# A change to a kernel

A Trainium2 kernel in raw Bass. Each change is traced through the code before it is run; then its result is given, and at the end why.

## The inputs

From the reference program:

~~~python
D_MODEL = 1024
BATCH = 1
SEQ = 512
DEPTH = 2
HEAD_DIM = 64
A_HEADS = 8
A_KV_HEADS = 2
B_HEADS = 8
B_KV_HEADS = 2
IDX_HEADS = 8
IDX_DIM = 64
WINDOW = 128
BLOCK = 128
TOPK_MAX = 256
ROPE_THETA = 10000.0
D_FF = ((-(-8 * D_MODEL // 3)) + 255) // 256 * 256
ALPHA = (2.0 * DEPTH) ** 0.25
BETA = (8.0 * DEPTH) ** -0.25
A_Q = A_HEADS * HEAD_DIM
A_KV = A_KV_HEADS * HEAD_DIM
B_Q = B_HEADS * HEAD_DIM
B_KV = B_KV_HEADS * HEAD_DIM
I_Q = IDX_HEADS * IDX_DIM
I_K = IDX_DIM
I_W = IDX_HEADS
_PIECES = [A_Q, A_KV, A_KV, B_Q, B_KV, B_KV, I_Q, I_K]
SPLITS = [int(v) for v in np.cumsum(_PIECES)]
D_IN = SPLITS[-1] + I_W
kernel_name = "hybrid_swa_sink_dsa_deepnorm_adaln"
_drawn_inputs = setup_inputs
def setup_inputs(seed: int = 0) -> dict:
    key = jax.random.key(seed)
    ks = jax.random.split(key, 20)
    f32 = jnp.float32
    nrm = lambda k, shape, s: jax.random.normal(k, shape, f32) * s
    x = nrm(ks[0], (BATCH, SEQ, D_MODEL), 1.0)
    c = nrm(ks[1], (BATCH, D_MODEL), 1.0)
    offset = jax.random.randint(ks[2], (BATCH, 1), 0, 1024, dtype=jnp.int32)
    positions = offset + jnp.arange(SEQ, dtype=jnp.int32)[None, :]
    w_ada = nrm(ks[3], (DEPTH, D_MODEL, 6 * D_MODEL), 0.5 * D_MODEL ** -0.5)
    b_ada = nrm(ks[4], (DEPTH, 6 * D_MODEL), 0.01)
    col_scale = np.ones((D_IN,), np.float32)
    col_scale[SPLITS[1]:SPLITS[2]] = BETA
    col_scale[SPLITS[4]:SPLITS[5]] = BETA
    w_in = nrm(ks[5], (DEPTH, D_MODEL, D_IN), D_MODEL ** -0.5) * jnp.asarray(col_scale)
    attn_sinks = nrm(ks[6], (DEPTH, A_HEADS), 1.0)
    g_a = 1.0 + nrm(ks[7], (DEPTH, A_Q), 0.02)
    g_b = 1.0 + nrm(ks[8], (DEPTH, B_Q), 0.02)
    w_o = nrm(ks[9], (DEPTH, A_Q + B_Q, D_MODEL), BETA * (A_Q + B_Q) ** -0.5)
    ln1_g = 1.0 + nrm(ks[10], (DEPTH, D_MODEL), 0.02)
    ln1_b = nrm(ks[11], (DEPTH, D_MODEL), 0.02)
    w_gate = nrm(ks[12], (DEPTH, D_MODEL, D_FF), D_MODEL ** -0.5)
    w_up = nrm(ks[13], (DEPTH, D_MODEL, D_FF), D_MODEL ** -0.5)
    w_down = nrm(ks[14], (DEPTH, D_FF, D_MODEL), BETA * D_FF ** -0.5)
    ln2_g = 1.0 + nrm(ks[15], (DEPTH, D_MODEL), 0.02)
    ln2_b = nrm(ks[16], (DEPTH, D_MODEL), 0.02)
    return {"x": x, "c": c, "positions": positions, "w_ada": w_ada, "b_ada": b_ada,
            "w_in": w_in, "attn_sinks": attn_sinks, "g_a": g_a, "g_b": g_b, "w_o": w_o,
            "ln1_g": ln1_g, "ln1_b": ln1_b, "w_gate": w_gate, "w_up": w_up, "w_down": w_down,
            "ln2_g": ln2_g, "ln2_b": ln2_b}
def setup_inputs(seed=0):
    import zlib
    import numpy as np
    out = dict(_drawn_inputs(seed))
    spreads = {}
    factors = {'attn_sinks': 4.013, 'g_a': 6.032, 'g_b': 5.72}
    for name, (base, spread) in spreads.items():
        noise = np.random.default_rng([zlib.crc32(name.encode()), seed]).standard_normal(out[name].shape)
        drawn = base * np.exp(spread * noise) if base else spread * noise
        out[name] = __import__('jax').numpy.asarray(drawn.astype(out[name].dtype))
    for name, factor in factors.items():
        out[name] = (out[name] * factor).astype(out[name].dtype)
    return out
~~~

## The kernel

This version passes the check below. Parts that the changes do not touch are left out, as marked.

~~~python
from contextlib import ExitStack
import numpy as np
import concourse.bass as bass
from concourse import mybir
F32 = mybir.dt.float32
F32R = mybir.dt.float32r
I32 = mybir.dt.int32
ALU = mybir.AluOpType
ACT = mybir.ActivationFunctionType
P = 128
D_MODEL, SEQ, DEPTH = 1024, 512, 2
HD = 64
HEADS = 8
KV_HEADS = 2
PAIRS = HEADS // KV_HEADS
TOPK = min(256, SEQ // 4)
D_FF = ((-(-8 * D_MODEL // 3)) + 255) // 256 * 256
ALPHA = (2.0 * DEPTH) ** 0.25
LN_EPS, RMS_EPS = 1e-5, 1e-6
ROPE_THETA = 10000.0
T = SEQ // P
KD = D_MODEL // P
HALF = D_MODEL // 2
FC = D_FF // P
FG = (12, FC - 12)
PW = 1024
CW = (512, 328, 512, 256, 512)
CK = (2, 2, 2, 4, 2)
CP = tuple(KD // k for k in CK)
C0P = tuple(sum(CP[:c]) for c in range(5))
WO_P = sum(CP)
GU_P = (WO_P + 8, WO_P + 8 + 2 * FG[0] + FG[0])
DN_P = (GU_P[0] + 2 * FG[0], GU_P[1] + 2 * FG[1])
NP = DN_P[1] + FG[1]
RING = 4
assert NP % RING == 0 and NP == 92 and D_MODEL == 1024 and SEQ == 512
PHASES = [(C0P[c], CP[c]) for c in range(5)] + [(WO_P, 4), (WO_P + 4, 4)]
for _g in range(2):
    PHASES += [(DN_P[_g], FG[_g] // 2), (DN_P[_g] + FG[_g] // 2, FG[_g] // 2)]
WO0, WO1, DN00, DN01, DN10, DN11 = range(5, 11)
BANKS = {0: 0, 1: 4, 2: 0, 3: 0, WO0: 0, WO1: 4, DN00: 0, DN01: 4, DN10: 4, DN11: 0}
GU_BANK = (4, 0)
UNITS = [("A", t) for t in range(T)] + [("B", 0), ("B", 1), ("B", 3), ("B", 2)]
IDX_TILES = (3, 2, 1)
WO0_ORDER = (0, 3, 1, 2)
SC_AT = (None, 0, 256, 640)
SC_W = 1152
# ... lines 48 to 53 stand in the diff
LAG_T, LAG_V = 3, 5
LAG_NORM, LAG_ROOT, LAG_SCALE, LAG_Y, LAG_SPLIT = 6, 7, 8, 11, 12
QB_FRONT = 3
QB_STEPS = (None,) * QB_FRONT + (1,) + tuple(4 + 5 * n // 2 for n in range((T - 1) * CP[4]))
ROPE_AT = tuple(QB_STEPS[CP[4] * t + CP[4] - 1] + 2 for t in range(T))
QB_AT = (9, 21, 30, 45)
ASIDE = range(2 * KD + 4, 3 * KD)
WO_AT = (42, 47, 52, 57)
GATE_AT = 63
GAIN_AT = (39, 44, 49, 54, 58, 60, 62, 64)
AFFINE_AT = (4, 8, 18, 28)
EARLY_ROUNDS = 2
INDEX_ROUNDS = 3
ROUNDS_AT = {1: [5 * n // 2 for n in range(TOPK // 8 - EARLY_ROUNDS)],
             2: [8, 12, 16, 19, 24, 26, 29] + [39, 41, 43, 46, 48, 50, 52],
             3: [1 + 13 * n // 4 for n in range(TOPK // 8 - EARLY_ROUNDS - INDEX_ROUNDS)]}
ROUND_TILES = {i: [t for t in IDX_TILES if i in ROUNDS_AT[t]] for i in range(64)}
MASKS_AT = {36: (1,), 41: (3,), 54: (2,)}
SH1, SC1, SH2, SC2, GT1, GT2 = range(6)
ADA_ORDER = ((0, SH1), (0, SC1), (0, SH2), (0, GT1), (0, SC2), (1, SH1), (1, SC1), (1, SH2), (1, SC2),
             (0, GT2), (1, GT1), (1, GT2))
ADA_COLUMNS = 8
SUM_FIRST = ((1, 3, 5, 7), (8, 9, 10))
VECTOR_FIRST = ((0, 2, 4, 6), (11, 12, 13, 14, 15))
MOD_WIDE = (P, 64)
TAKEN = -3.3e38
CUT = -3.1e38
NEG = -1.0e38
def keys_of(unit):
    kind, t = unit
    lo = max(t - 1, 0) * P if kind == "A" else 0
    return lo, (t + 1) * P
def build_trunk(nc, x, c_col, positions, inv_freq, weights, w_ada, b_ada, b_gate, ln_col, ln_row, sinks, g_col, out):
    with ExitStack() as ctx:
        def sb(name, shape, dt=F32, on=ctx):
            return on.enter_context(nc.sbuf_tensor(name, shape, dt))
        def sem(name):
            return ctx.enter_context(nc.semaphore(name))
        bank = [ctx.enter_context(nc.psum_tensor(f"bank{i}", [P, 512], F32)) for i in range(8)]
        w_raw = sb("w_raw", [P, RING, PW])
        w_hi = sb("w_hi", [P, RING, PW], F32R)
        w_lo = sb("w_lo", [P, RING, PW], F32R)
        xs = sb("xs", [P, T, D_MODEL])
        hT_hi = sb("hT_hi", [P, KD, SEQ], F32R)
        hT_lo = sb("hT_lo", [P, KD, SEQ], F32R)
        scratch = sb("scratch", [P, PW])
        ada_w = sb("ada_w", [P, RING, PW])
        ada_acc = sb("ada_acc", [P, 2, PW])
        gt_row = sb("gt_row", [P, D_MODEL])
        g_row = sb("g_row", [P, D_MODEL])
        b_row = sb("b_row", [P, D_MODEL])
        ident = sb("ident", [P, P])
        ones = sb("ones", [P, P])
# ... lines 107 to 181 left out
        proj_evac = sem("proj_evac")
# ... lines 183 to 227 left out
        mod_taken = sem("mod_taken")
# ... lines 229 to 279 left out
        def at_evac(l, c, t):
            return at_chunk(l, c, t) - T
# ... lines 282 to 297 left out
        def s_bank(n):
            return bank[3 + n % 2] if n < QB_FREE else bank[(QB_BANK, 3, 4)[(n - QB_FREE) % 3]]
# ... lines 300 to 358 left out
        def _(pool):
# ... lines 360 to 376 left out
            def rope(l, c, t):
                pool.wait_ge(proj_evac, at_evac(l, c, t))
# ... lines 379 to 385 left out
            def rope_keys(l, t):
                pool.wait_ge(proj_evac, at_evac(l, 3, t))
# ... lines 388 to 511 left out
        def _(pe):
# ... lines 513 to 533 left out
            def reduce_mod(g, b):
                pe.wait_ge(ada_used, ring_place((g + 1) * KD))
                if g == 2:
                    pe.wait_ge(aside_summed, 4)
                for k in range(KD):
                    m = pe.matmul(bank[b][:, k:k + 1], ada_acc[:, g % 2, k * P:(k + 1) * P], ones[:, 0:1],
                                  start=True, stop=True)
                m.then_inc(mod_reduced, 1)
# ... lines 542 to 677 left out
                        if pair == 0 and j == 1:
                            transpose_x(2 * l, T - 1, 4)
            def project(l, c, j0, j1):
                def wait_tile(t):
                    if c == 1:
                        pe.wait_ge(h_scaled_dve, scaled_dve(2 * l, T - 1))
                        pe.wait_ge(h_scaled_act, at_tile(2 * l, T - 1))
                    else:
                        if l == 0:
                            pe.wait_ge(rotated, at_roped(l, 0, t))
                        else:
                            pe.wait_ge(proj_evac, at_evac(l, 0, t))
                accumulate(l, c, j0, j1, hT_hi, hT_lo, CK[c], CW[c], wait_tile)
            def finish_queries(l, t):
                p0, n = PHASES[2]
                rows = slice(t * P, (t + 1) * P)
                for j in range(2, n):
                    if t == 0:
                        wait_piece(l, p0 + j)
                    s = slot(l, p0 + j)
                    for kk in range(CK[2]):
                        k = j * CK[2] + kk
                        cols = slice(kk * CW[2], (kk + 1) * CW[2])
                        m = split_product(bank[BANKS[2] + t][:], hT_hi[:, k, rows], hT_lo[:, k, rows],
                                          w_hi[:, s, cols], w_lo[:, s, cols], False, k == KD - 1)
                    if t == T - 1:
                        m.then_inc(piece_used, 1)
                if t < T - 1:
                    m.then_inc(tile_done, 1)
            def project_keys(l, j, tiles):
                p = PHASES[3][0] + j
                s = slot(l, p)
                for t in tiles:
                    if t == 0:
                        wait_piece(l, p)
                    if j == 0:
                        pe.wait_ge(proj_evac, at_evac(l, 2, t))
                    rows = slice(t * P, (t + 1) * P)
                    for kk in range(CK[3]):
                        k = j * CK[3] + kk
                        cols = slice(kk * CW[3], (kk + 1) * CW[3])
                        m = split_product(bank[BANKS[3] + t][:, 0:CW[3]], hT_hi[:, k, rows], hT_lo[:, k, rows],
                                          w_hi[:, s, cols], w_lo[:, s, cols], k == 0, k == KD - 1)
                    if t == T - 1:
                        m.then_inc(piece_used, 1)
                    elif j == CP[3] - 1:
                        m.then_inc(tile_done, 1)
            def wait_bank2(l, before):
                kind, n = before
                if kind == "y":
                    pe.wait_ge(yT_hi, at_unit(l, n))
                    pe.wait_ge(yT_lo, at_unit(l, n))
                elif kind == "qb":
                    pe.wait_ge(qk_ready, at_chunk(l, 4, n))
                else:
                    pe.wait_ge(proj_evac, at_evac(l, 3, T - 1))
                    if l == 0:
                        pe.wait_ge(mod_taken, 3)
            def transpose_q(l, c, t, before=None):
                pe.wait_ge(roped, at_roped(l, c, t))
                if c == 0:
                    pe.wait_ge(proj_evac, at_evac(l, 1, t))
                elif c == 2:
                    pe.wait_ge(idx_acc, 24 * (l + 1))
                    if t == T - 1:
                        pe.wait_ge(qk_ready, at_chunk(l, 2, 0))
                else:
                    wait_bank2(l, before)
                for j in range(4):
                    m = pe.transpose(bank[qk_bank(c, t)][:, j * P:(j + 1) * P],
                                     pq[:, (c // 2) % 2, t, j * P:(j + 1) * P], ident[:])
                m.then_inc(qk_transposed, 1)
            def transpose_keys(l, c, t):
                pe.wait_ge(keys_roped, at_roped(l, c, t))
                if t == 0:
                    if c == 1:
                        pe.wait_ge(qk_ready, at_chunk(l, 0, 1))
                    else:
                        pe.wait_ge(proj_evac, at_evac(l, 3, 0))
                for j, b in enumerate((4, 5) if c == 1 else (0,)):
                    m = pe.transpose(bank[b][:, t * P:(t + 1) * P], pk[:, t, j * P:(j + 1) * P], ident[:])
                m.then_inc(qk_transposed, 1)
            def index_scores(l, i, h0, h1):
                t = IDX_TILES[i]
                for h in range(h0, h1):
                    n = 24 * l + 8 * i + h
                    if i == 0 and h < 3:
                        pe.wait_ge(qk_ready, at_chunk(l, 1, 0))
                    elif i == 0 and h == 3:
                        pe.wait_ge(qk_ready, at_chunk(l, 1, T - 1))
                    else:
                        pe.wait_ge(idx_acc, n - 3)
                    g = 64 * (h % 2)
                    pe.matmul(index_bank(h)[:, 0:(t + 1) * P], qT[g:g + HD, 0, h // 2, t * P:(t + 1) * P],
                              kiT[g:g + HD, 0:(t + 1) * P], start=True, stop=True).then_inc(idx_scored, 1)
            def pair_scores(l, u, h):
                t = UNITS[u][1]
                n = 8 * u + h
                pe.wait_ge(masked, at_head(l, u, h) - 2)
                if h == 0:
                    pe.wait_ge(qk_ready, at_chunk(l, 4, t))
                for i in range(2):
                    half = slice(i * HD, (i + 1) * HD)
                    pe.matmul(s_bank(n + i)[:, 0:(t + 1) * P], qT[half, 0, h // 2, t * P:(t + 1) * P],
                              kT[half, 0, i, 0:(t + 1) * P], start=True, stop=True).then_inc(scored, 1)
            def head_scores(l, u, h):
                kind, t = UNITS[u]
                lo, hi = keys_of(UNITS[u])
                n = 8 * u + h
                if n < 2:
                    pe.wait_ge(qk_ready, at_chunk(l, 3, T - 1))
                    pe.wait_ge(proj_evac, at_evac(l, 3, T - 1))
                else:
# ... lines 791 to 796 stand in the diff
                    pe.wait_ge(keys_zeroed, 2 * (l + 1))
                a = int(kind == "A")
                pe.matmul(s_bank(n)[:, 0:hi - lo], qT[:, a, h // 2, t * P:(t + 1) * P],
                          kT[:, a, h % 2, lo:hi], start=True, stop=True).then_inc(scored, 1)
            def transpose_p(l, u, h):
                lo, hi = keys_of(UNITS[u])
                pe.wait_ge(probs, at_head(l, u, h))
                if before := back(u, h, 2):
                    wait_pT(pe, l, *before)
                n = 8 * u + h
                for b in range((hi - lo) // P):
                    m = pe.transpose(bank[6 + h % 2][:, b * P:(b + 1) * P],
                                     prob[:, n % P_RING, b * P:(b + 1) * P], ident[:])
                m.then_inc(p_transposed, 1)
            def head_values(l, u, h):
                kind, t = UNITS[u]
                lo, hi = keys_of(UNITS[u])
                wait_pT(pe, l, u, h)
                if h == 0:
                    if u >= 2:
                        pe.wait_ge(y_ready, at_unit(l, u - 2))
                    else:
                        pe.wait_ge(proj_evac, at_evac(l, 3, T - 1))
                v = v_a if kind == "A" else v_b
                g = 64 * (h % 2)
                nb = (hi - lo) // P
                w = P if h < HEADS - 1 else HD
                for b in range(nb):
                    m = pe.matmul(bank[u % 2][:, h * HD:h * HD + w], pT[:, h % PT_RING, b * P:(b + 1) * P],
                                  v[:, lo // P + b, g:g + w], start=b == 0, stop=b == nb - 1)
                m.then_inc(av_done, 1)
            def transpose_y(l, u, before):
                pe.wait_ge(y_ready, at_unit(l, u))
                wait_bank2(l, before)
                for j in range(4):
                    m = pe.transpose(bank[2][:, j * P:(j + 1) * P], y[:, u % 2, j * P:(j + 1) * P], ident[:])
                m.then_inc(y_transposed, 1)
            def project_qb(l, t, j):
                p = PHASES[4][0] + j
                if t == 0:
                    wait_piece(l, p)
                if j == 0 and t > 0:
                    pe.wait_ge(proj_evac, at_evac(l, 4, t - 1))
                rows = slice(t * P, (t + 1) * P)
                s = slot(l, p)
                for kk in range(CK[4]):
                    k = j * CK[4] + kk
                    cols = slice(kk * CW[4], (kk + 1) * CW[4])
                    m = split_product(bank[QB_BANK][:], hT_hi[:, k, rows], hT_lo[:, k, rows],
                                      w_hi[:, s, cols], w_lo[:, s, cols], k == 0, k == KD - 1)
                if t == T - 1:
                    m.then_inc(piece_used, 1)
                elif j == CP[4] - 1:
                    m.then_inc(tile_done, 1)
            def out_first(l, t):
                p0, n = PHASES[WO0]
                pe.wait_ge(yT_lo, at_unit(l, UNITS.index(("B", t))))
                if t < 2:
                    pe.wait_ge(y_squared, at_unit(l, 6 + t))
                elif t == 3:
                    pe.wait_ge(masked, at_head(l, 7, 7))
                rows = slice(t * P, (t + 1) * P)
                for j in range(n):
                    if t == WO0_ORDER[0]:
                        wait_piece(l, p0 + j)
                    s = slot(l, p0 + j)
                    for kk in range(2):
                        k = 2 * j + kk
                        cols = slice(kk * 512, (kk + 1) * 512)
                        m = split_product(bank[t][:], hT_hi[:, k, rows], hT_lo[:, k, rows],
                                          w_hi[:, s, cols], w_lo[:, s, cols], k == 0, k == KD - 1)
                    if t == WO0_ORDER[-1]:
                        m.then_inc(piece_used, 1)
                if t != WO0_ORDER[-1]:
                    m.then_inc(tile_done, 1)
# ... lines 872 to 877 stand in the diff
                        pair_scores(l, i // 8, i % 8)
                    if 0 <= i - LAG_T < 64:
                        transpose_p(l, (i - LAG_T) // 8, (i - LAG_T) % 8)
                    if i in QB_STEPS:
                        project_qb(l, QB_STEPS.index(i) // CP[4], QB_STEPS.index(i) % CP[4])
                    if 0 <= i - LAG_V < 64:
                        head_values(l, (i - LAG_V) // 8, (i - LAG_V) % 8)
                    if i == 64 + LAG_V:
                        pe.wait_ge(masked, at_head(l, 7, 7))
                        spread_gate(l, 0, 4)
                    if i - 64 - LAG_V in (0, 1):
                        out_first(l, WO0_ORDER[i - 64 - LAG_V])
                    if i in QB_AT:
                        transpose_q(l, 4, QB_AT.index(i), in_bank2)
                        in_bank2 = ("qb", QB_AT.index(i))
                    if (i - LAG_Y) % 8 == 7 and i > LAG_Y:
                        transpose_y(l, (i - LAG_Y) // 8, in_bank2)
                        in_bank2 = ("y", (i - LAG_Y) // 8)
            def gate_up(l, g):
                s0 = slot(l, GU_P[g])
                b0 = GU_BANK[g]
                def first_product(j, half):
                    cols = slice(half * 256, (half + 1) * 256)
                    dst = bank[b0 + j][:, cols]
                    s = (s0 + j) % RING
                    def product_of(w_part, h_part, first=False, last=False):
                        for k in range(KD):
                            m = pe.matmul(dst, w_part[:, s, k * P:(k + 1) * P], h_part[:, k, cols],
                                          start=first and k == 0, stop=last and k == KD - 1)
                        return m
                    if half == 0:
                        pe.wait_ge(gate_read if j % 2 == 0 else gu_ready, gu_before(l, g) + j // 2 + 1)
                        pe.wait_ge(z_done, at_z(l, WO1, j))
                        pe.wait_ge(hi_ready, converted(l, GU_P[g] + j))
                    if j == 0:
                        pe.wait_ge(h_hi, at_tile(2 * l + 1, 2 * half + 1))
                    product_of(w_hi, hT_hi, first=True)
                    if j == 0:
                        pe.wait_ge(lo_ready, converted(l, GU_P[g]))
                        product_of(w_lo, hT_hi)
                        pe.wait_ge(h_lo, at_tile(2 * l + 1, 2 * half + 1))
                        return product_of(w_hi, hT_lo, last=True)
                    product_of(w_hi, hT_lo)
                    pe.wait_ge(lo_ready, converted(l, GU_P[g] + j))
                    return product_of(w_lo, hT_hi, last=True)
                def wait_turn(j, i):
                    pe.wait_ge(hi_ready, i * 4 + converted(l, GU_P[g] + j))
                    pe.wait_ge(lo_ready, i * 4 + converted(l, GU_P[g] + j))
                    pe.wait_ge(gate_read if j % 2 == 0 else gu_ready, i * 2 + (gu_before(l, g) + j // 2 + 1))
                def product(j, cols):
                    s = (s0 + j) % RING
                    for k in range(KD):
                        w = slice(k * P, (k + 1) * P)
# ... lines 931 to 957 left out
            def down(l, g, half):
# ... lines 959 to 963 left out
                def wait_tile(t):
                    if q == DN00 and t == 0:
                        pe.wait_ge(h_scaled_dve, scaled_dve(2 * l + 1, T - 1))
                        pe.wait_ge(h_scaled_act, at_tile(2 * l + 1, T - 1))
                        pe.wait_ge(z_done, at_z(l, WO0, T - 1))
                    elif q == DN00 and t == T - 1:
                        pe.wait_ge(mod_taken, ADA_COLUMNS)
                    elif q in (DN01, DN11) and t == 0:
                        pe.wait_ge(gt_taken, 2 * l + 2)
                        pe.wait_ge(gu_ready, gu_before(l, g) + FG[g] + 2)
                        pe.wait_ge(gate_read, gu_before(l, g) + FG[g] + 2)
                    elif q == DN10:
                        pe.wait_ge(z_done, at_z(l, DN01, t))
                if q == DN00:
                    accumulate(l, q, 0, 2, gu_hi, gu_lo, 2, 512, wait_tile, wait_rows)
                    pe.wait_ge(gu_ready, gu_before(l, g) + FG[g] + 2)
                    pe.wait_ge(gate_read, gu_before(l, g) + FG[g] + 2)
                    spread_gate(l, 1, 4)
                if not last:
                    accumulate(l, q, 2 if q == DN00 else 0, PHASES[q][1], gu_hi, gu_lo, 2, 512, wait_tile, wait_rows)
                    return
                accumulate(l, q, 0, PHASES[q][1] - 4, gu_hi, gu_lo, 2, 512, wait_tile)
                for t in range(T):
                    finish_tile(l, q, t, gu_hi, gu_lo, wait_tile)
                    if l + 1 < DEPTH and t > 0:
                        transpose_x(2 * l + 2, t - 1, 4)
            pe.wait_ge(consts, 4)
            pe.wait_ge(ada_scaled, 2)
            keep_clock(11)
            first_mod(0, True, True)
            first_mod(0, False, False)
            keep_clock(6)
            first_mod(1, False, True)
            first_mod(1, True, False)
            pe.wait_ge(rope_table, 2)
            transpose_x(0, 0, 4)
            pe.wait_ge(mod_taken, 2)
            transpose_x(0, 1, 4)
            for l in range(DEPTH):
                project_first(l)
                project(l, 1, 0, 4)
                project(l, 2, 0, 1)
                for t in range(T):
                    transpose_q(l, 0, t)
                project(l, 2, 1, 2)
                for t in range(T):
                    transpose_keys(l, 1, t)
                for t in range(T):
                    index_scores(l, t // 2, 4 * (t % 2), 4 * (t % 2) + 4)
                    finish_queries(l, t)
                index_scores(l, 2, 0, 4)
                project_keys(l, 0, (0, 1))
                index_scores(l, 2, 4, 8)
                project_keys(l, 0, (2, 3))
                project_keys(l, 1, range(T))
                for t in range(T):
# ... lines 1020 to 1028 stand in the diff
                attention(l)
                def wait_wo1(t):
                    if t == 0:
                        pe.wait_ge(gt_taken, 2 * l + 1)
                        pe.wait_ge(masked, at_head(l, 7, 7))
                        wait_pT(pe, l, 7, 6)
                        wait_pT(pe, l, 7, 7)
                    if l == 0 and t == 3:
                        pe.wait_ge(mod_taken, 4)
                out_first(l, WO0_ORDER[2])
                pe.wait_ge(masked, at_head(l, 7, 7))
                wait_pT(pe, l, 7, 6)
                wait_pT(pe, l, 7, 7)
                out_first(l, WO0_ORDER[3])
                if l == 0:
                    reduce_mod(4, 7)
                for t in range(T):
                    finish_tile(l, WO1, t, hT_hi, hT_lo, wait_wo1)
                    if t == 0:
                        pe.wait_ge(z_done, at_z(l, WO0, T - 1))
                    else:
                        transpose_x(2 * l + 1, t - 1, 0)
                for g in range(2):
                    gate_up(l, g)
                    down(l, g, 0)
                    down(l, g, 1)
        @block.scalar
        def _(act):
            conv = [0]
            def convert(l, upto):
                while conv[0] < min(l * NP + upto, DEPTH * NP):
                    p = conv[0]
                    if WO_P <= p % NP < WO_P + 8:
                        act.wait_ge(weight_gained, 8 * l + p % NP - WO_P + 1)
                    else:
                        act.wait_ge(raw_in[p % RING], 16 * (p // RING + 1))
                    act.wait_ge(piece_used, p + 1)
                    nc.scalar.activation(w_hi[:, p % RING, :], w_raw[:, p % RING, :], ACT.Copy).then_inc(hi_ready, 1)
                    conv[0] += 1
            def build_h(stage, t, b0, upto):
                act.wait_ge(coef_ready, stage + 1)
                act.wait_ge(x_transposed, at_tile(stage, t))
                parts_free(act, stage, t)
                if t == 0 and stage % 2 == 1:
                    act.wait_ge(yT_lo, at_unit(stage // 2, 7))
                    act.wait_ge(gt_taken, 2 * (stage // 2) + 1)
                elif t == 0 and stage > 0:
                    act.wait_ge(gt_taken, stage)
                for k in range(dve_chunks(stage, t), KD):
                    m = nc.scalar.activation(h_part(stage, t)[:, k * P:(k + 1) * P],
                                             bank[b0 + 2 * (t % 2) + k // 4][:, (k % 4) * P:(k % 4 + 1) * P],
                                             ACT.Identity, scale=hcoef[:, stage, 0, k:k + 1],
                                             bias=hcoef[:, stage, 1, k:k + 1])
                m.then_inc(h_scaled_act, 1)
# ... lines 1083 to 1088 left out
            def evacuate(l, c, t):
                wait_phase(act, l, c, t)
                src = bank[QB_BANK if c == 4 else BANKS[c] + t]
                if c in (0, 2, 4):
# ... lines 1093 to 1098 left out
                    nc.scalar.activation(pq[:, (c // 2) % 2, t, :], src[:], ACT.Copy).then_inc(proj_evac, 1)
                elif c == 1:
# ... lines 1101 to 1107 left out
                    nc.scalar.activation(wi[:, t, :], src[:, HD + 2 * P:HD + 2 * P + HEADS], ACT.Copy,
                                         scale=HEADS ** -0.5 * HD ** -0.5).then_inc(proj_evac, 1)
                else:
# ... lines 1111 to 1113 left out
                    nc.scalar.activation(v_a[:, t, P:P + HD], src[:, P:P + HD], ACT.Copy).then_inc(proj_evac, 1)
# ... lines 1115 to 1288 left out
        def _(dve):
# ... lines 1290 to 1345 left out
            def take_mod(g, b):
                dve.wait_ge(mod_reduced, columns_to(g))
                if g == 0:
                    for k in (0, 4):
                        m = nc.vector.tensor_tensor(mod[:, g, k:k + 4], bank[2 + k // 4][:, 0:4 * P:P],
                                                    modb[:, g, k:k + 4], ALU.add)
                else:
                    sums = bank[b][:, 0:64 * KD:64] if g == 1 else bank[b][:, 0:KD]
                    m = nc.vector.tensor_tensor(mod[:, g, :], sums, modb[:, g, :], ALU.add)
                m.then_inc(mod_taken, 1)
                dve.wait_ge(mod_taken, columns_to(g))
# ... lines 1357 to 1390 left out
            def rope(l, c, t):
                dve.wait_ge(proj_evac, at_evac(l, c, t))
# ... lines 1393 to 1569 left out
                    if t == 2:
                        convert_next(4)
                    split_h(stage, t)
            def affine(stage, t):
                dve.wait_ge(row_in, 32 * stage)
                dve.wait_ge(x_transposed, at_tile(stage, t))
                step(nc.vector.tensor_tensor(xs[:, t, :], xs[:, t, :], g_row[:], ALU.mult))
                nc.vector.tensor_tensor(xs[:, t, :], xs[:, t, :], b_row[:], ALU.add).then_inc(affine_done, 1)
                dve.wait_ge(affine_done, at_tile(stage - 1, t))
            def rope_tables():
                two_pi = 2.0 * np.pi
                c1 = np.float32(np.round(two_pi * 2 ** 8) / 2 ** 8)
                c2 = np.float32(np.round((two_pi - float(c1)) * 2 ** 20) / 2 ** 20)
                c3 = np.float32(two_pi - float(c1) - float(c2))
                magic = 1.5 * 2 ** 23
                pos_f = top8[:, 0, 0:T]
                step(nc.vector.tensor_copy(pos_f, angles[:, 0, 32:36].bitcast(I32)))
                ang = angles[:, 0, 64:192]
                for t in range(T):
                    m = nc.vector.tensor_scalar(ang[:, t * 32:(t + 1) * 32], angles[:, 0, 0:32],
                                                pos_f[:, t:t + 1], None, ALU.mult)
                step(m)
                turns = bank[4][:, P:3 * P]
                nc.vector.tensor_scalar(turns[:, 0:128], ang, 1.0 / two_pi, None, ALU.mult)
                step(nc.vector.tensor_scalar(turns[:, 128:256], ang, 1.0 / two_pi, 0.25, ALU.mult, ALU.add))
                step(nc.vector.tensor_scalar(turns, turns, magic, None, ALU.add))
                step(nc.vector.tensor_scalar(turns, turns, -magic, None, ALU.add))
                r = angles[:, 1, 0:256]
                for i in range(2):
                    m = nc.vector.scalar_tensor_tensor(out=r[:, i * 128:(i + 1) * 128],
                                                       in0=turns[:, i * 128:(i + 1) * 128], scalar=-float(c1),
                                                       in1=ang, op0=ALU.mult, op1=ALU.add)
                step(m)
                step(nc.vector.scalar_tensor_tensor(out=r, in0=turns, scalar=-float(c2), in1=r,
                                                    op0=ALU.mult, op1=ALU.add))
                reduced = bank[5][:, 0:2 * P]
                step(nc.vector.scalar_tensor_tensor(out=reduced, in0=turns, scalar=-float(c3), in1=r,
                                                    op0=ALU.mult, op1=ALU.add))
                r = reduced
                step(nc.vector.tensor_scalar(r[:, 128:256], r[:, 128:256], float(np.float32(np.pi / 2)), None,
                                             ALU.add))
                pi = float(np.nextafter(np.float32(np.pi), np.float32(0)))
                nc.vector.tensor_scalar(r, r, pi, -pi, ALU.min, ALU.max).then_inc(rope_angle, 1)
            def rope_signs():
                dve.wait_ge(rope_table, 2)
                s = angles[:, 1, 0:128].rearrange("p (t d) -> p t d", t=T)
                c = angles[:, 1, 128:256].rearrange("p (t d) -> p t d", t=T)
                nc.vector.tensor_scalar(sin_t[:, :, 0:32], s, -1.0, None, ALU.mult)
                nc.vector.tensor_copy(sin_t[:, :, 32:64], s)
                nc.vector.tensor_copy(cos_t[:, :, 0:32], c)
                nc.vector.tensor_copy(cos_t[:, :, 32:64], c).then_inc(tables_ready, 1)
                dve.wait_ge(tables_ready, 1)
            def attention(l):
# ... lines 1623 to 1628 stand in the diff
                        if h == 7 and UNITS[u][0] == "A":
                            sink_difference(l, u)
                    for t in ROUND_TILES.get(i, ()):
                        top_replace(t)
                    for t in MASKS_AT.get(i, ()):
                        top_mask(t)
                    if 0 <= i - LAG_T < 64:
                        u, h = (i - LAG_T) // 8, (i - LAG_T) % 8
                        if on_dve(u, h):
                            copy_p(l, u, h)
                    for lag, part in ((LAG_NORM, norm_y), (LAG_ROOT, ask_root), (LAG_SPLIT, split_y)):
                        if (i - lag) % 8 == 7 and i > lag:
                            part(l, (i - lag) // 8)
                    if i == 64 + LAG_ROOT:
                        take_gate(l, 0, 4)
                        if l == 0:
                            ada_group(4, 0, 4)
                        residual(l, WO0, WO0_ORDER[0], True)
                        if l == 0:
                            ada_group(4, 4, 7)
                conv[0] += 4
            def feed(l, g):
                p0 = GU_P[g]
                f0 = gu_before(l, g)
                s0 = slot(l, p0)
                with_ada = (l, g) == (0, 0)
                def low_half(i, j):
                    s = (s0 + j) % RING
                    dve.wait_ge(hi_ready, i * 4 + converted(l, p0 + j))
                    nc.vector.tensor_tensor(w_lo[:, s, :], w_raw[:, s, :], w_hi[:, s, :].bitcast(F32),
                                            ALU.subtract).then_inc(lo_ready, 1)
                def ada_pieces(i, acc, k0, k1):
                    for k in range(k0, k1):
                        n = 4 * KD + k
                        dve.wait_ge(ada_in[n % RING], i * (16 * KD // RING) + 16 * ring_lap(n))
                        if k == 0:
                            m = nc.vector.tensor_scalar(acc, ada_w[:, n % RING, :], cc[:, 1, 0:1], None, ALU.mult)
                        else:
                            dve.wait_ge(ada_used, i * KD + ring_place(n))
                            m = nc.vector.scalar_tensor_tensor(out=acc, in0=ada_w[:, n % RING, :],
                                                               scalar=cc[:, 1, k:k + 1], in1=acc,
                                                               op0=ALU.mult, op1=ALU.add)
                        m.then_inc(ada_used, 1)
                for i0, i1 in ((0, 1), (1, 5), (5, 6)) if with_ada else ((0, FG[g] // 2),):
                    with dve.Fori(i0, i1) as i:
                        for f in range(2):
                            if with_ada and i0 > 0:
                                ada_pieces(i, ada_acc[:, acc_of(4 + i0), :], 4 * f, 4 * f + 4)
                            low_half(i, 2 * f + 4)
                            dve.wait_ge(piece_used, i * 4 + used(l, p0 + 2 * f + 1))
                            dve.wait_ge(gate_read, i * 2 + (f0 + f + 1 + 2))
                            nc.vector.tensor_tensor(gu[:, f, :], bank[GU_BANK[g] + 2 * f + 1][:], silu_g[:, f, :],
                                                    ALU.mult).then_inc(gu_ready, 1)
# ... lines 1682 to 1688 left out
                        if with_ada and i1 == 5:
# ... lines 1690 to 1695 left out
                            nc.vector.tensor_tensor(mod[:, bass.ds(i + 4, 1), :], mod_sum[:].unsqueeze(1),
                                                    modb[:, bass.ds(i + 4, 1), :], ALU.add).then_inc(mod_taken, 1)
                if with_ada:
                    dve.wait_ge(mod_taken, ADA_COLUMNS)
                conv[0] += 4 * (FG[g] // 2)
            nc.vector.sem_inc(gu_ready, 2)
            dve.wait_ge(consts, 4)
            nc.vector.sem_inc(ada_used, 2 * KD)
            dve.wait_ge(rope_table, 1)
            first_vector(0)
            first_vector(1)
            dve.wait_ge(small_in, 16 * 4)
            take_mod(0, 2)
            rope_signs()
            step(nc.vector.tensor_scalar(nsink[:], nsink[:], -1.0, None, ALU.mult))
            take_mod(1, 6)
            h_coefficients(0)
            for t in range(T):
                scale_h(0, t, 4)
                if t == 0:
                    convert(0, 1)
                if t == 1:
                    convert(0, 3)
                split_h(0, t)
                convert(0, (2, 4, 4, 4)[t])
            for l in range(DEPTH):
                convert(l, 4)
                if l == 0:
                    for t in range(2):
                        rope_direct(t)
                    convert(l, C0P[1] + 1)
                    ada_group(2, 0, 2)
                    convert(l, C0P[1] + 2)
                    for t in range(2, T):
                        rope_direct(t)
                    convert(l, C0P[1] + 3)
                    ada_group(2, 2, 4)
                    convert(l, C0P[1] + 4)
                    ada_group(3, 0, 2)
                    convert(l, C0P[2] + 1)
                    ada_group(3, 2, 4)
                convert(l, C0P[2] + 2)
                for t in range(T):
                    rope(l, 1, t)
                convert(l, C0P[3])
                if l == 0:
                    dve.wait_ge(aside_summed, 2)
                    ada_group(3, 4, 8)
                for n in range(6):
                    for h in range(4):
                        add_index_head(l, n // 2, 4 * (n % 2) + h)
                    if n < 2:
                        convert(l, C0P[3] + n + 1)
                    if n >= 6 - INDEX_ROUNDS:
                        top_max(3)
                        top_replace(3)
# ... lines 1752 to 1759 stand in the diff
                    ada_group(4, 7)
                residual(l, WO0, WO0_ORDER[2], True)
                convert(l, WO_P + 8)
                residual(l, WO0, WO0_ORDER[3], True)
                if l == 0:
                    take_mod(4, 7)
                    h_coefficients(1)
                else:
                    h_coefficients(3)
                last_tiles(l, WO1, 0)
                feed(l, 0)
                if l == 0:
                    h_coefficients(2)
                affine(2 * l + 1, 0)
                affine(2 * l + 1, 1)
                convert(l, DN_P[0] + 5)
                take_gate(l, 1, 4)
                for t in range(2, T):
                    affine(2 * l + 1, t)
                    convert(l, DN_P[0] + 4 + t)
                for half in range(2):
                    q = DN00 + half
                    convert(l, PHASES[q][0] + PHASES[q][1] + (3, 2)[half])
                    for t in range(T):
                        residual(l, q, t, True)
                    if (l, half) == (0, 0):
                        ada_group(10)
                convert(l, GU_P[1] + 4)
                feed(l, 1)
                convert(l, DN_P[1] + 5)
                if l == 0:
                    ada_group(11)
                for t in range(T):
                    convert(l, DN_P[1] + 5 + t)
                    residual(l, DN10, t, False)
                convert(l, NP)
                if l + 1 < DEPTH:
                    last_tiles(l, DN11, 4)
                else:
                    for t in range(T):
                        residual(l, DN11, t, False)
                        moments(l, 1, t)
                        output_tile(t)
def weight_pieces(w_in, w_o, w_gate, w_up, w_down):
    a_q, a_k, a_v, b_q, b_k, b_v, i_q, i_k, i_w = np.split(
        w_in, np.cumsum([512, 128, 128, 512, 128, 128, 512, 64]), axis=-1)
    chunks = [i_q, np.concatenate([i_k, b_k, b_v, i_w], -1), paired(a_q, -1),
              np.concatenate([a_k, a_v], -1), paired(b_q, -1)]
    out = np.zeros((DEPTH, NP, P, PW), np.float32)
    w_o = np.concatenate([paired(w_o[:, :512], 1), paired(w_o[:, 512:], 1)], 1)
    for c, w in enumerate(chunks):
        for j in range(CP[c]):
            for kk in range(CK[c]):
# ... lines 1813 to 1851 left out
    before = np.concatenate([np.stack([one, zero])[None], rows[:-1]])
# ... lines 1853 to 1876 left out
~~~

## The check

Each version is built for the chip and then run in the instruction-level simulator with its race detector on. The run must end, and the outputs must be finite and agree with the reference within bounds. A version can fail by a data race, a semaphore race, a deadlock, NaN or inf, wrong values, a read of memory that it has not written, or a refusal by the build. The simulator fills memory that was never written with NaN and refuses most reads of bytes that still belong to an earlier tile. The race detector takes semaphore waits and drains, with what follows from them, as order. Queue order serves between TensorE's matmuls and transposes, except in the row-tile case below; on another engine it does not order a compute instruction's write after an earlier compute instruction's read, whatever the distance. It also counts as data races, when nothing orders them, two engines on one PSUM bank and 32-partition quadrant, reads included; two matmuls from different row tiles of one tiling mode into one bank and quadrant; and two Pool instructions in which different Q7 cores both read or both write the same 16 partitions, the cores being counted from each operand's start partition. A wait on an engine's compute instruction covers its earlier compute instructions. Most reads of SBUF or PSUM bytes last written under another tensor's name are refused, padding included.

## Change 1, to the kernel above

~~~diff
--- before.py
+++ after.py
@@ -48,6 +48,7 @@
 P_RING = 4
 QB_BANK = 5
 QB_FREE = 40
+REDUCE_AT = 36
 PAIRS_FROM = 48
 PT_RING = 4
 DVE_HEADS = (3, 7)
@@ -791,6 +792,8 @@
                     pe.wait_ge(masked, at_head(l, u, h) - (2 if n < QB_FREE else 3))
                 if n == QB_FREE:
                     pe.wait_ge(proj_evac, at_evac(l, 4, T - 1))
+                    if l == 0:
+                        pe.wait_ge(mod_taken, 3)
                 if kind == "B" and h == 0:
                     pe.wait_ge(qk_ready, at_chunk(l, 4, t))
                 if n == 0:
@@ -872,6 +875,9 @@
             def attention(l):
                 in_bank2 = ("chunk", 3)
                 for i in range(64 + LAG_Y):
+                    if i == REDUCE_AT and l == 0:
+                        pe.wait_ge(proj_evac, at_evac(l, 4, T - 1))
+                        reduce_mod(2, QB_BANK)
                     if i < PAIRS_FROM:
                         head_scores(l, i // 8, i % 8)
                     elif i < 64 and i % 2 == 0:
@@ -1020,9 +1026,6 @@
                     transpose_q(l, 2, t)
                 for j in range(2):
                     project_qb(l, 0, j)
-                if l == 0:
-                    pe.wait_ge(proj_evac, at_evac(l, 3, 2))
-                    reduce_mod(2, 2)
                 for t in range(T):
                     transpose_keys(l, 3, t)
                 project_qb(l, 0, 2)
@@ -1623,6 +1626,8 @@
                 for i in range(64 + LAG_SPLIT):
                     for t in ROUND_TILES.get(i, ()):
                         top_max(t)
+                    if i == REDUCE_AT + 2 and l == 0:
+                        take_mod(2, QB_BANK)
                     if i < 64:
                         u, h = i // 8, i % 8
                         mask_scores(l, u, h)
@@ -1752,8 +1757,6 @@
                 convert(l, C0P[4] + 3)
                 top_rounds(0, EARLY_ROUNDS)
                 convert(l, C0P[4] + 4)
-                if l == 0:
-                    take_mod(2, 2)
                 attention(l)
                 residual(l, WO0, WO0_ORDER[1], True)
                 if l == 0:
~~~

### Trace

1. The hunks in order.
 - Constants: `REDUCE_AT = 36` is a new Python integer.
 - `head_scores`, TensorE: at n == QB_FREE (40), layer 0, an extra `pe.wait_ge(mod_taken, 3)` before bank 5 takes scores.
 - `attention`, TensorE: at i == 36, layer 0, a wait on `proj_evac` for chunk 4, tile 3, then `reduce_mod(2, QB_BANK)`. It writes bank 5 columns 0..7, reads `ada_acc[:, 0]`, and increments `mod_reduced`.
 - TensorE layer loop: the wait `at_evac(l, 3, 2)` and `reduce_mod(2, 2)` (bank 2) are removed, after `project_qb(l, 0, 0..1)`.
 - `attention`, VectorE: at i == 38, layer 0, `take_mod(2, QB_BANK)`, which reads bank 5, writes `mod[:, 2, :]` and increments `mod_taken`.
 - VectorE layer loop: `take_mod(2, 2)` before `attention(l)` is removed.

2. Legality of the new operands. The matmul writes `bank[5][:, k:k+1]`, one fp32 column in PSUM with start and stop set, the same form as before in another bank. `take_mod` reads `bank[b][:, 0:KD]`, eight fp32 columns in PSUM, plus `modb` in SBUF. That is one PSUM tensor input, which VectorE may take. No new buffer exists, so no space sum is needed.

3. Is bank 5 free at i = 36? QB_STEPS is three None, then 1, then 4 + 5n//2 for n = 0..11. It lists thirteen steps after the None entries, hence sixteen in all, which is 4 tiles × CP[4] = 4 pieces. The last is 4 + 55//2 = 31. `project_qb` for tile 3, piece 3 is thus issued at i = 31. The new wait covers its evacuation by ScalarE, which reads `src[:]` from bank 5. Scores with n < 40 go to banks 3 and 4. The reduction at 36 has bank 5 to itself.

4. Is bank 5 free again for scores at n = 40? `s_bank(40)` gives `(QB_BANK, 3, 4)[0]`, bank 5. The added wait `mod_taken >= 3` stands before that matmul, provided that value 3 comes from the take of group 2. TensorE reaches n = 40 at i = 40, and VectorE takes at its i = 38, before masking head 38. VectorE's earlier masks need scores up to 37, which TensorE issues by i = 37. Locally this handshake makes no cycle.

5. Does `ada_acc[:, 0]` keep group 2 until i = 36? Index g % 2 = 0 is shared by groups 2 and 4. The printed VectorE lines start `ada_group(4, 0, 4)` only at i == 64 + LAG_ROOT = 71. That follows `take_mod(2, QB_BANK)` at i = 38, whose wait on `mod_reduced` covers the reduction. Group 3 uses index 1. The ordering holds.

6. Which increments give `mod_taken`? `take_mod(0, 2)` and `take_mod(1, 6)` before the layer loop give 2. `take_mod(2, ...)` gives 3. `take_mod(4, 7)` after the WO0 residuals gives 4, matching `pe.wait_ge(mod_taken, 4)` in `wait_wo1`. `feed` adds for i = 1..4, giving 8 = ADA_COLUMNS. The constants agree, so 3 is reached only by group 2's take. That take is now VectorE's attention step 38.

7. Who else waits for 3? Besides the added line in `head_scores`, `wait_bank2` has, in its last branch:
 `pe.wait_ge(proj_evac, at_evac(l, 3, T - 1))`
 `if l == 0: pe.wait_ge(mod_taken, 3)`
 This guarded bank 2 while the reduction used it. The diff leaves these lines in place. Does anything reach that branch before i = 36?

8. `attention` on TensorE starts with `in_bank2 = ("chunk", 3)`. The kind "chunk" is neither "y" nor "qb", so it takes that last branch. The first users of `in_bank2` by hand:
 - i = 0..8: `i in QB_AT` is false, since QB_AT = (9, 21, 30, 45). `(i - LAG_Y) % 8 == 7 and i > LAG_Y` needs i > 11, first true at i = 18.
 - i = 9: `transpose_q(l, 4, 0, in_bank2)`. With c = 4 neither `c == 0` nor `c == 2` holds, so `wait_bank2(l, ("chunk", 3))` is called. In layer 0 it issues `pe.wait_ge(mod_taken, 3)`.
 - Only afterwards is `in_bank2` set to ("qb", 0).

9. State at that point: TensorE's stream is at i = 9, `mod_taken` is 2, and `reduce_mod(2, QB_BANK)` stands later in the same stream, at i = 36. VectorE's `take_mod(2, QB_BANK)` opens with `dve.wait_ge(mod_reduced, columns_to(2))`. The reduction must supply that count, so even an unmasked run ahead could not raise `mod_taken`. VectorE also cannot get to step 38: `mask_scores` for heads past 9 needs scores that TensorE issues only after i = 9. The cycle is TensorE(i = 9) → `mod_taken` 3 → VectorE(i = 38) → `mod_reduced` → TensorE(i = 36).

10. Could a wait be passed out of order? The TensorE queue may only pull weight loads ahead of matmuls, as the Trainium skill's TensorE page says; matmuls stay in program order. A semaphore wait in the stream therefore holds the reduction. Before the change the reduction came ahead of the attention loop and VectorE took it before its own attention, so the value 3 could arrive by i = 9.

11. Does something fail before i = 9? The removed TensorE wait was `at_evac(l, 3, 2)`. `transpose_keys(l, 3, 0)` has its own `at_evac(l, 3, 0)` for bank 0. `head_scores` for n < 2 waits for `at_evac(l, 3, T - 1)`, covering bank 3's last projection. `head_values` with u = 0 waits for the same before bank 0 at i = 5. Bank 2 is not touched until i = 9. The VectorE removal drops only a `mod_reduced` wait and the `mod_taken` wait behind it; its following steps include masks gated by `scored`. The body of `mask_scores` is left out, but no printed early access depends on the removed pair.

12. Weighing: bank 5, `ada_acc` and the added waits are sound on the printed lines. The retained `mod_taken >= 3` in `wait_bank2` is met at i = 9 of layer 0, 27 steps before its only source, on every schedule. The forecast is that the kernel stops there, with TensorE and VectorE waiting on each other, before any value could be wrong.

Verdict before the run: it deadlocks (chance of passing: 2 in 100).

### Result

The version deadlocked.

~~~text
DeadlockException: Deadlock detected!
simulate(): machine quiescent with 17 timeline(s) still parked — deadlock:
  Core 0: PE waits for DVE, DVE waits for PE.
  The program has branches, so an instruction said to be still to come may never run.
  Core 0: PE is stuck at I-1446 (Matmult, kernel.py:748): mod_taken (Sem195) is 2 and must be >= 3. DVE I-8851 (TensorTensor, kernel.py:1357) would add 1, but comes 160 instructions after I-8617, where DVE is stuck; 2 more instructions would add to it.
  Core 0: DVE is stuck at I-8617 (EventSemaphore, just before kernel.py:1468): scored (Sem162) is 10 and must be >= 11. PE I-1451 (Matmult, kernel.py:802) would add 1, but comes 4 instructions after I-1446, where PE is stuck; 117 more instructions would add to it.
  Core 0: ACT is stuck at I-6654 (EventSemaphore, just before kernel.py:1125): qk_transposed (Sem157) is 16 and must be >= 17. PE I-1449 (Matmult, kernel.py:748) would add 1, but comes 3 instructions after I-1446, where PE is stuck; 23 more instructions would add to it.
  Core 0:
~~~

## Trying a fix

Steps 7 to 9 found this: I-1446 (kernel.py:748) holds TensorE at `mod_taken` 2, needing 3, while VectorE waits for `scored` 11. A repair must drop `wait_bank2`'s obsolete guard; bank 2 no longer holds the reduction, and `head_scores` already guards bank 5.

~~~diff
--- before.py
+++ after.py
@@ -733,6 +733,4 @@
                 else:
                     pe.wait_ge(proj_evac, at_evac(l, 3, T - 1))
-                    if l == 0:
-                        pe.wait_ge(mod_taken, 3)
             def transpose_q(l, c, t, before=None):
                 pe.wait_ge(roped, at_roped(l, c, t))
~~~

TensorE passes i = 9 on the chunk 3 evacuation, which still guards bank 2, and reaches the reduction at 36. `mod_taken` still counts 2, 3, 4, and n = 40 waits for 3. The remaining risk is the `proj_evac` wait at i = 36: ScalarE's place for the last chunk 4 evacuation is left out, though it likely follows i = 31 closely. A second fault seems unlikely. Chance of passing: 86 in 100.

The patched version passed the check.

The pass confirms that the stale guard was the fault and that in the last branch of `wait_bank2` the `proj_evac` wait is enough for bank 2; the patched version was not run on a chip. The patch cures the cycle, keeps the move to bank 5 and adds no order. The forecast's remark on ScalarE's last chunk 4 evacuation guessed at left-out lines, and said so; the run met no deadlock there. The printed lines show no other place to mend.

## Why change 1 failed

The deciding rule follows from the code's in-order queue: a wait cannot precede, in its own queue, the instruction on which its increment depends. Before the change `reduce_mod(2, 2)` and `take_mod(2, 2)` both stood ahead of `attention(l)`, so the wait could be met. A chip would hang too (not run); the Trainium skill's page on hangs lists unsatisfiable waits as a cause.

The trace in hindsight. The forecast was right. Steps 7 to 9 decided it, and they hold. In step 12 the 27 steps are 36 - 9, the distance to the reduction; the increment itself is at VectorE's i = 38.

Step 9 rested partly on left-out lines, the bodies of `mask_scores` and `columns_to`. The message confirms the first: VectorE waits for `scored` 11, and the `mod_taken` increment lies 160 instructions later. It also settles step 11's doubt about an earlier failure on this run. The patched version, which keeps the moved reduction and take, supports steps 3 to 6 in the simulator.

To carry over. When a produce and consume pair is moved later, to another PSUM bank or not, list every wait on its semaphore value, including those that guarded the old place. Find the first trip that reaches each one and check that neither half of the moved pair stands behind it, in the same queue or through waits on other engines.
